# A change to a kernel

A Trainium2 kernel in raw Bass. Each change is traced through the code before it is run; then its result is given, and at the end why.

## The inputs

From the reference program:

~~~python
D_MODEL = 1024
BATCH = 1
SEQ = 512
DEPTH = 2
HEAD_DIM = 64
A_GROUPS = ((128, 1), (512, 4), (2048, 16))
A_HEADS_PER_GROUP = 4
A_N_GROUPS = len(A_GROUPS)
A_WIDTH = A_N_GROUPS * A_HEADS_PER_GROUP * HEAD_DIM
A_OUT = A_HEADS_PER_GROUP * HEAD_DIM
BLK = 128
B_CHUNK = 128
B_GROUPS = 4
B_WIDTH = 512
B_GROUP_DIM = B_WIDTH // B_GROUPS
C_WINDOWS = (2, 4, 8, 16)
C_GROUPS = len(C_WINDOWS)
C_WIDTH = 512
C_GROUP_DIM = C_WIDTH // C_GROUPS
N_BRANCH = 3
D_FF = 2816
EPS = 1e-6
Q_OFF = 0
K_OFF = Q_OFF + A_WIDTH
V_OFF = K_OFF + A_WIDTH
UB_OFF = V_OFF + A_WIDTH
VB_OFF = UB_OFF + B_WIDTH
C_OFF = VB_OFF + B_WIDTH
G_OFF = C_OFF + C_WIDTH
IN_WIDTH = G_OFF + N_BRANCH * D_MODEL
kernel_name = "hybrid_dilated_gmlp_pool_macaron"
_drawn_inputs = setup_inputs
def setup_inputs(seed: int = 0) -> dict:
    key = jax.random.key(seed)
    ks = jax.random.split(key, 32)
    f32 = jnp.float32
    nrm = lambda k, shape, fan_in: jax.random.normal(k, shape, f32) * (fan_in ** -0.5)
    gain = lambda k, shape: 1.0 + 0.05 * jax.random.normal(k, shape, f32)
    small = lambda k, shape: 0.01 * jax.random.normal(k, shape, f32)
    L = DEPTH
    return {
        "x": jax.random.normal(ks[0], (BATCH, SEQ, D_MODEL), f32),
        "ffn1_norm": gain(ks[1], (L, D_MODEL)),
        "ffn1_w_gate": nrm(ks[2], (L, D_MODEL, D_FF), D_MODEL),
        "ffn1_w_up": nrm(ks[3], (L, D_MODEL, D_FF), D_MODEL),
        "ffn1_w_down": nrm(ks[4], (L, D_FF, D_MODEL), D_FF),
        "mix_norm": gain(ks[5], (L, D_MODEL)),
        "w_in": nrm(ks[6], (L, D_MODEL, IN_WIDTH), D_MODEL),
        "b_gate": small(ks[7], (L, N_BRANCH * D_MODEL)),
        "b_ln_g": gain(ks[8], (L, B_WIDTH)),
        "b_ln_b": small(ks[9], (L, B_WIDTH)),
        "b_w_s": nrm(ks[10], (L, B_GROUPS, B_CHUNK, B_CHUNK), B_CHUNK),
        "b_b_s": gain(ks[11], (L, B_GROUPS, B_CHUNK)),
        "c_w": nrm(ks[12], (L, C_GROUPS, C_GROUP_DIM, C_GROUP_DIM), C_GROUP_DIM),
        "c_scale": gain(ks[13], (L, C_GROUPS, C_GROUP_DIM)),
        "w_proj_a": nrm(ks[14], (L, A_OUT, D_MODEL), A_OUT),
        "w_proj_b": nrm(ks[15], (L, B_WIDTH, D_MODEL), B_WIDTH),
        "w_proj_c": nrm(ks[16], (L, C_WIDTH, D_MODEL), C_WIDTH),
        "w_out": nrm(ks[17], (L, D_MODEL, D_MODEL), D_MODEL),
        "ffn2_norm": gain(ks[18], (L, D_MODEL)),
        "ffn2_w_gate": nrm(ks[19], (L, D_MODEL, D_FF), D_MODEL),
        "ffn2_w_up": nrm(ks[20], (L, D_MODEL, D_FF), D_MODEL),
        "ffn2_w_down": nrm(ks[21], (L, D_FF, D_MODEL), D_FF),
        "final_norm": gain(ks[22], (D_MODEL,)),
    }
def setup_inputs(seed=0):
    import zlib
    import numpy as np
    out = dict(_drawn_inputs(seed))
    spreads = {}
    factors = {'b_gate': 8.0,
     'b_ln_g': 4.196,
     'b_ln_b': 31.628,
     'b_b_s': 2.793,
     'c_scale': 2.969,
     'ffn2_norm': 3.483}
    for name, (base, spread) in spreads.items():
        noise = np.random.default_rng([zlib.crc32(name.encode()), seed]).standard_normal(out[name].shape)
        drawn = base * np.exp(spread * noise) if base else spread * noise
        out[name] = __import__('jax').numpy.asarray(drawn.astype(out[name].dtype))
    for name, factor in factors.items():
        out[name] = (out[name] * factor).astype(out[name].dtype)
    return out
~~~

## The kernel

This version passes the check below. Parts that the changes do not touch are left out, as marked.

~~~python
from contextlib import ExitStack, contextmanager
import concourse.bass as bass
from concourse import mybir
F32 = mybir.dt.float32
F32R = mybir.dt.float32r
BF16 = mybir.dt.bfloat16
I32 = mybir.dt.int32
ALU = mybir.AluOpType
ACT = mybir.ActivationFunctionType
P = 128
EPS = 1e-6
HEAD_DIM = 64
HEADS = 4
GROUPS = 3
WINDOW0 = 128
RES = 4
CHUNK = 128
POOL_WINDOWS = (2, 4, 8, 16)
PAD = 16
MASKED = -1e30
UNIT_K = 8
UNIT_N = 256
class Count:
    def __init__(self, start=0):
        self.base, self.local, self.outer = start, 0, []
    def next(self, n=1):
        self.local += n
        return self.base + self.local
    def now(self, more=0):
        return self.base + (self.local + more)
    def enter(self, i, per):
        self.outer.append((self.base, self.local))
        self.base, self.local = self.base + self.local + i * per, 0
    def leave(self, rounds, per):
        base, local = self.outer.pop()
        self.base, self.local = base, local + rounds * per
@contextmanager
def rounds(eng, n, counts, **per):
    with eng.Fori(0, n) as i:
        for name, c in counts.items():
            c.enter(i, per.get(name, 0))
        yield i
        wrong = {name: c.local for name, c in counts.items() if c.local != per.get(name, 0)}
        assert not wrong, wrong
    for name, c in counts.items():
        c.leave(n, per.get(name, 0))
def trunk(nc, x, ffn1_norm, ffn1_w_gate, ffn1_w_up, ffn1_w_down, mix_norm, w_in, b_gate, b_ln_g,
          b_ln_b, b_w_s, b_b_s, c_w, c_scale, w_proj_a, w_proj_b, w_proj_c, w_out, ffn2_norm,
          ffn2_w_gate, ffn2_w_up, ffn2_w_down, final_norm, out):
    DEPTH, D, FF = ffn1_w_gate.shape
    S = x.shape[1]
    KD = D // P
    KF = FF // P
    FF_UNITS = FF // UNIT_N
    D_PAIRS = D // UNIT_N
    TILES = S // P
    A_OUT = HEADS * HEAD_DIM
    A_WIDTH = GROUPS * A_OUT
    BW = b_ln_g.shape[1]
    KA, KB = A_OUT // P, BW // P
    Q_OFF, K_OFF, V_OFF = 0, A_WIDTH, 2 * A_WIDTH
    UB_OFF = 3 * A_WIDTH
    VB_OFF, C_OFF, G_OFF = UB_OFF + BW, UB_OFF + 2 * BW, UB_OFF + 3 * BW
    ATT = HEADS * RES
    KEYS = S + 2 * P
    QK_UNITS = ((0, 1), (2, 3), (4, 5))
    UNITS_PER_LAYER = 2 * (2 * FF_UNITS + D_PAIRS * 3) + 6 + GROUPS + 7 + 6 * D_PAIRS + D_PAIRS
    EV0, EV1 = 47, 47
    DOWN_K = [(k, min(k + UNIT_K, KF)) for k in range(0, KF, UNIT_K)]
    assert (S, D, TILES, RES, KD) == (4 * P, 8 * P, 4, 4, 8) and len(DOWN_K) == 3 and UNITS_PER_LAYER % 2 == 0
    assert FF % UNIT_N == 0 and D_PAIRS == 4 and BW == 2 * UNIT_N == S
    with ExitStack() as ctx:
        base = 16512
        def at(name, offset, cols, dt=F32):
            return nc.alloc_sbuf_tensor_at(name, [P, cols], dt, offset=base + offset)
        KB_ = 1024
# ... lines 77 to 91 left out
        M = 118 * KB_
# ... lines 93 to 106 left out
        CP = PAD + S
        c_pad = at("c_pad", M + 24 * KB_, 4 * CP)
        sums = [at(f"sums{s}", M + 36 * KB_ + s * 3 * KB_, CP) for s in range(2)]
# ... lines 110 to 134 left out
        T_FINAL = DEPTH * KD
        T_MIX = T_FINAL + KD
        T_FFN2 = T_MIX + DEPTH * KD
        T_BGATE = T_FFN2 + DEPTH * KD
        T_CSCALE = T_BGATE + DEPTH * 3 * KD
        N_VEC = T_CSCALE + DEPTH * KB
        assert N_VEC <= P
        TABLE_AT = 2 * S - P
        psum = [ctx.enter_context(nc.psum_tensor(f"psum{s}", [P, 2 * S], F32)) for s in range(2)]
        side = [ctx.enter_context(nc.psum_tensor(f"side{s}", [P, 2 * S], F32)) for s in range(2)]
        def sem(name):
            return ctx.enter_context(nc.semaphore(name))
# ... lines 147 to 198 left out
        SLOTS = 18
        MASK_STEPS = 1 + P // RES + (RES - 1) + 3 * RES
        OUT_DVE = ((0, 0, D), (2, 0, D), (3, 0, D // 2))
        OUT_ACT = ((1, 0, D), (3, D // 2, D))
        OUT_BANKS = (2, 1, 0, 1)
        def attended(s):
            if s in (0, 9) or not 0 < s < SLOTS:
                return None
            return s - 1 if s < 9 else s - 2
        def pair(t, d, n=2 * S):
            return t[:, bass.ds(d * (2 * S), n)]
        @block.sync
        def _(sp):
            counts = dict(split_made=Count())
            row = 0
            for vec in (ffn1_norm, final_norm, mix_norm, ffn2_norm, b_gate, c_scale):
                if len(vec.shape) == 1:
                    src = vec.rearrange("(k p) -> k p", p=P)
                elif len(vec.shape) == 2:
                    src = vec.rearrange("l (k p) -> (l k) p", p=P)
                else:
                    src = vec.rearrange("l k p -> (l k) p")
                sp.dma_start(vectors[row:row + src.shape[0], :], src).then_inc(vectors_loaded, 16)
                row += src.shape[0]
            def load(parts):
                slot = load.slot
                sp.wait_ge(split_made, counts["split_made"].next())
                n = sum(src.shape[2] for src in parts)
                dst = raw[slot][:, 0:UNIT_K * n].rearrange("p (k n) -> p k n", n=n)
                for c, src in reversed(list(enumerate(parts))):
                    w = src.shape[2]
                    sp.dma_start(dst[:, 0:src.shape[1], c * w:(c + 1) * w], src).then_inc(raw_loaded[slot], 16)
                load.slot = 1 - slot
            load.slot = 0
            def view(w, layer, col, n, k0=0, k1=None):
                src = w[bass.ds(layer, 1)].rearrange("a (k p) n -> p (a k) n", p=P)
                return src[:, k0:k1 or src.shape[1], bass.ds(col, n)]
            def load_ffn(layer, w_gate, w_up, w_down):
                with rounds(sp, FF_UNITS, counts, split_made=2) as i:
                    for w in (w_gate, w_up):
                        load([view(w, layer, i * UNIT_N, UNIT_N)])
                with rounds(sp, D_PAIRS // 2, counts, split_made=2 * len(DOWN_K)) as half:
                    for d in range(2):
                        for k0, k1 in DOWN_K:
                            load([view(w_down, layer, half * (2 * UNIT_N) + d * UNIT_N, UNIT_N, k0, k1)])
            with rounds(sp, DEPTH, counts, split_made=UNITS_PER_LAYER) as layer:
# ... lines 245 to 250 left out
                for jp in range(2):
                    for a in QK_UNITS:
                        views = [view(w_in, layer, (Q_OFF if c < GROUPS else K_OFF) + (c % GROUPS) * A_OUT + jp * P, P)
                                 for c in a]
                        if jp == 0 and a == QK_UNITS[2]:
                            load(views[0:1])
                            load(views[1:2])
                        else:
                            load(views)
                def load_merge(col):
                    for g in range(3):
                        load([view(w_in, layer, G_OFF + g * D + col, UNIT_N)])
                    for w in (w_proj_a, w_proj_b, w_proj_c):
                        load([view(w, layer, col, UNIT_N)])
                load_merge(0)
                with rounds(sp, D_PAIRS - 1, counts, split_made=6) as i:
# ... lines 267 to 276 left out
        def _(pool):
            def fill(t, c):
                nc.gpsimd.memset(t, c).then_inc(consts_made, 1)
# ... lines 280 to 311 left out
            for layer in range(DEPTH):
                pool.wait_ge(side_evacuated[1], 4 + layer * 3)
                nc.gpsimd.affine_select(out=w_sT[:, :], in_=w_sT[:, :], compare_op=ALU.is_ge, fill=0.0, base=0,
                                        pattern=[[0, KB], [1, CHUNK]], channel_multiplier=-1).then_inc(w_sT_made, 1)
        @block.tensor
        def _(pe):
            counts = {k: Count() for k in ("ev0", "ev1", "sv0", "sv1", "h", "acc", "act", "w_sT", "pooled",
                                           "vb", "p", "pT", "head", "y", "merged", "exp")}
            counts["unit"] = Count(2)
            pe_slot = [0]
            def begin(s):
                pe.wait_ge(evacuated[s], counts[f"ev{s}"].next())
                return psum[s]
            def begin_side(s):
                pe.wait_ge(side_evacuated[s], counts[f"sv{s}"].next())
                return side[s]
            def unit():
                pe.wait_ge(split_made, counts["unit"].next())
                slot = pe_slot[0]
                pe_slot[0] = 1 - slot
                return w_hi[slot], w_lo[slot]
            def columns(dst, w, x_hi, x_lo, ks, first, last, x_k0=0, need=None):
                whi, wlo = w
                order = [(c, k) for c in range(2) for k in ks]
                if need:
                    order = [(c, k) for part in (ks[:-2], ks[-2:]) for c in range(2) for k in part]
                for c, k in order:
                    o = dst[:, c * S:(c + 1) * S]
                    if c == 0 and need:
                        need(k)
                    if True:
                        a = slice(k * UNIT_N + c * P, k * UNIT_N + (c + 1) * P)
                        b = slice((x_k0 + k) * S, (x_k0 + k + 1) * S)
                        for n, (l, r) in enumerate(((whi, x_hi), (whi, x_lo), (wlo, x_hi))):
                            mm = nc.tensor.matmul(o, l[:, a], r[:, b], start=first and k == ks[0] and n == 0,
                                                  stop=last and k == ks[-1] and n == 2)
                return mm
            def part(dst, w, x_hi, x_lo, q0, q1):
                whi, wlo = w
                for q in range(q0, q1):
                    c, k, n = q // (3 * KD), q // 3 % KD, q % 3
                    l, r = ((whi, x_hi), (whi, x_lo), (wlo, x_hi))[n]
                    mm = nc.tensor.matmul(dst[:, c * S:(c + 1) * S], l[:, k * UNIT_N + c * P:k * UNIT_N + (c + 1) * P],
                                          r[:, k * S:(k + 1) * S], start=(k == 0 and n == 0), stop=(k == KD - 1 and n == 2))
                return mm
            def one_column(o, w):
                whi, wlo = w
                for k in range(KD):
                    for n, (l, r) in enumerate(((whi, h_hi), (whi, h_lo), (wlo, h_hi))):
                        mm = nc.tensor.matmul(o, l[:, k * P:(k + 1) * P], r[:, k * S:(k + 1) * S],
                                              start=(k == 0 and n == 0), stop=(k == KD - 1 and n == 2))
                return mm
            def need_h(k):
                if k % 2 == 0:
                    pe.wait_ge(h_ready, counts["h"].next())
            def norm_sums(by_token):
                pe.wait_ge(acc_ready, counts["acc"].next(1 + D_PAIRS))
                o = begin_side(0)
                for c in range(2):
                    mm = nc.tensor.matmul(o[:, 0:S], ones[:, :], acc[:, c * S:(c + 1) * S], start=(c == 0), stop=(c == 1))
                if by_token:
                    mm = token_sums(o, S)
                mm.then_inc(side_done[0], 1)
            def token_sums(o, at_col, n=2 * TILES):
                for t in range(n):
                    for c in range(2):
                        a = acc[:, c * S:(c + 1) * S]
                        a = a[:, t * P:(t + 1) * P] if t < TILES else \
                            a.rearrange("p (i r) -> p r i", r=RES)[:, t - TILES, :]
                        mm = nc.tensor.matmul(o[:, at_col + t:at_col + t + 1], a, ones[:, 0:1], start=(c == 0), stop=(c == 1))
                return mm
            def ffn():
                o = begin(0)
                columns(o, unit(), h_hi, h_lo, range(KD), True, True, need=need_h).then_inc(unit_done, 1)
                norm_sums(False)
                o = begin(1)
                columns(o, unit(), h_hi, h_lo, range(KD), True, True).then_inc(unit_done, 1)
                with rounds(pe, FF_UNITS - 1, counts, unit=2, ev0=1, ev1=1):
                    for s in range(2):
                        o = begin(s)
                        columns(o, unit(), h_hi, h_lo, range(KD), True, True).then_inc(unit_done, 1)
                counts["act"].next(FF_UNITS)
                with rounds(pe, D_PAIRS // 2, counts, unit=2 * len(DOWN_K), ev0=1, ev1=1):
                    for s in range(2):
                        o = begin(s)
                        for n, (k0, k1) in enumerate(DOWN_K):
                            pe.wait_ge(act_ready, counts["act"].now(k1 // 2 - FF_UNITS))
                            columns(o, unit(), act_hi, act_lo, range(k1 - k0), n == 0, n == len(DOWN_K) - 1,
                                    x_k0=k0).then_inc(unit_done, 1)
            pe.wait_ge(consts_made, 3)
            outs = (begin(0), begin(1), begin_side(0), begin_side(1))
            for t in range(TILES):
                pe.wait_ge(x_loaded[t], 16)
                for k in range(KD):
                    if t == 1 and k == KD - 1:
                        pe.wait_ge(side_evacuated[1], counts["sv1"].next())
                    col = (k % 2) * S + t * P
                    mm = nc.tensor.transpose(outs[k // 2][:, col:col + P], x_in[:, t * D + k * P:t * D + (k + 1) * P],
                                             ident[:, :])
                    if t == TILES - 1 and k % 2 == 1:
                        mm.then_inc(turned, 1)
                if t == 0:
                    pe.wait_ge(vectors_loaded, 16 * 6)
                    nc.tensor.transpose(side[1][:, TABLE_AT:TABLE_AT + N_VEC], vectors[0:N_VEC, :],
                                        ident[0:N_VEC, 0:N_VEC]).then_inc(side_done[1], 1)
            with rounds(pe, DEPTH, counts, unit=UNITS_PER_LAYER, ev0=EV0, ev1=EV1,
                        sv0=6 + ATT, sv1=3, h=3 * D_PAIRS, acc=3 * (1 + D_PAIRS), act=2 * FF_UNITS, w_sT=1, pooled=4,
                        vb=1, p=ATT, pT=ATT, head=ATT, y=2, merged=D_PAIRS, exp=0) as layer:
                ffn()
                o = begin(0)
                columns(o, unit(), h_hi, h_lo, range(KD), True, True, need=need_h).then_inc(unit_done, 1)
                norm_sums(True)
                pe.wait_ge(head_made, counts["head"].now(1))
                pe.wait_ge(params_loaded, 16 * 5 + layer * (16 * 5))
                o = begin_side(1)
                for g in range(KB):
                    mm = nc.tensor.transpose(o[:, g * P:(g + 1) * P], w_s[:, g * P:(g + 1) * P], ident[:, :])
                mm.then_inc(side_done[1], 1)
                o = begin(1)
                columns(o, unit(), h_hi, h_lo, range(KD), True, True).then_inc(unit_done, 1)
                def pool_out(s):
                    pe.wait_ge(pooled, counts["pooled"].next(2))
                    o = begin_side(s)
                    for c in range(2):
                        g = 2 * s + c
                        mm = nc.tensor.matmul(o[:, c * S:(c + 1) * S], cw[:, g * P:(g + 1) * P],
                                              c_pad[:, g * CP + PAD:(g + 1) * CP], start=True, stop=True)
                    mm.then_inc(side_done[s], 1)
                for u in range(2):
                    o = begin(u)
                    columns(o, unit(), h_hi, h_lo, range(KD), True, True).then_inc(unit_done, 1)
                    pool_out(u)
                def rows(s, n, x_of):
                    o = begin(s)
                    whi, wlo = unit()
                    for t in range(TILES):
                        d = o[:, t * UNIT_N:t * UNIT_N + n]
                        for k in range(KD):
                            b = slice(k * n, (k + 1) * n)
                            for m, (l, r) in enumerate(((h_hi, whi), (h_lo, whi), (h_hi, wlo))):
                                mm = nc.tensor.matmul(d, x_of(l[:, k * S:(k + 1) * S], t), r[:, b],
                                                      start=(k == 0 and m == 0), stop=(k == KD - 1 and m == 2))
                    mm.then_inc(unit_done, 1)
                natural = lambda a, t: a[:, t * P:(t + 1) * P]
                residue = lambda a, t: a.rearrange("p (i r) -> p r i", r=RES)[:, t, :]
                for u in range(2):
                    rows(u, UNIT_N, natural)
                for u in range(GROUPS):
                    rows(u % 2, UNIT_N, residue)
                    if u > 0:
                        s = u - 1
                        if u == 1:
                            pe.wait_ge(w_sT_made, counts["w_sT"].next())
                            pe.wait_ge(vb_ready, counts["vb"].next())
                        o = begin_side(s)
                        for c in range(2):
                            g = 2 * s + c
                            for t in range(TILES):
                                mm = nc.tensor.matmul(o[:, c * S + t * P:c * S + (t + 1) * P],
                                                      vb[:, t * BW + g * P:t * BW + (g + 1) * P],
                                                      w_sT[:, g * P:(g + 1) * P], start=True, stop=True)
                        mm.then_inc(side_done[s], 1)
                for s in (1, 0):
                    columns(begin(s), unit(), h_hi, h_lo, range(KD), True, True).then_inc(unit_done, 1)
                o = begin(1)
                for c in range(2):
                    one_column(o[:, c * S:(c + 1) * S], unit()).then_inc(unit_done, 1)
                def scores(n):
                    j, r = divmod(n, RES)
                    rows_ = slice((j % 2) * HEAD_DIM, (j % 2 + 1) * HEAD_DIM)
                    t = qk[j // 2]
                    o = begin_side(0)
                    col = 0
                    for g in range(GROUPS):
                        q, k = g * S + r * P, (GROUPS + g) * S
                        keys = t[rows_, k:k + S] if g == 0 else t[rows_, k + r * P:k + (r + 1) * P]
                        width = S if g == 0 else P
                        mm = nc.tensor.matmul(o[:, col:col + width], t[rows_, q:q + P], keys, start=True, stop=True)
                        col += width
                    mm.then_inc(side_done[0], 1)
                def transposes(n):
                    pe.wait_ge(p_made, counts["p"].next())
                    pe.wait_ge(head_made, counts["head"].next())
                    for c in range(KEYS // P):
                        mm = nc.tensor.transpose(side[1][:, c * P:(c + 1) * P], p_tile[n % 2][:, c * P:(c + 1) * P], ident[:, :])
                    mm.then_inc(pT_written, 1)
                def values(n):
                    j, r = divmod(n, RES)
                    pe.wait_ge(pT_made, counts["pT"].next())
                    out_rows = slice((j % 2) * HEAD_DIM, (j % 2 + 1) * HEAD_DIM)
                    o = side[1][out_rows, KEYS:KEYS + P]
                    for c in range(KEYS // P):
                        g, t = (0, c) if c < TILES else (c - TILES + 1, r)
                        col = t * A_WIDTH + g * A_OUT + j * HEAD_DIM
                        mm = nc.tensor.matmul(o, v[:, col:col + HEAD_DIM], pT[:, c * P:(c + 1) * P],
                                              start=(c == 0), stop=(c == KEYS // P - 1))
                    mm.then_inc(head_done, 1)
                pair_of = (0, 1, 0, 1, 0, 1)
                STEP = 3 * 2 * KD // 6
                for s in range(SLOTS):
                    m, third = divmod(s, 3)
                    this, after = attended(s), attended(s + 1)
                    if third == 0:
                        o = begin(pair_of[m])
                        w = unit()
                    if this is not None and after is not None:
                        scores(after)
                    start, end = 2 * STEP * third, 2 * STEP * (third + 1)
                    before, between = (STEP, STEP) if s < SLOTS - 1 else (STEP // 2, STEP - 2)
                    part(o, w, h_hi, h_lo, start, start + before)
                    if this is None:
                        if s == 0:
                            pe.wait_ge(side_evacuated[1], counts["sv1"].now(1))
                        pe.wait_ge(evacuated[1 - pair_of[m]], counts[f"ev{1 - pair_of[m]}"].now(1))
                        scores(after)
                    else:
                        transposes(this)
                    mm = part(o, w, h_hi, h_lo, start + before, start + before + between)
                    if third == 2 and s < SLOTS - 1:
                        mm.then_inc(unit_done, 1)
                    if this is not None:
                        values(this)
                part(o, w, h_hi, h_lo, start + before + between, end).then_inc(unit_done, 1)
                def project():
                    columns(begin(0), unit(), ya_hi, ya_lo, range(KA), True, True).then_inc(unit_done, 1)
                    columns(begin(1), unit(), yb_hi, yb_lo, range(KB), True, True).then_inc(unit_done, 1)
                    columns(begin(0), unit(), yc_hi, yc_lo, range(KB), True, True).then_inc(unit_done, 1)
                pe.wait_ge(head_made, counts["head"].now(1))
                pe.wait_ge(y_ready, counts["y"].next(2))
                project()
                with rounds(pe, D_PAIRS - 1, counts, unit=6, ev0=3, ev1=3):
                    for s in (1, 0, 1):
                        columns(begin(s), unit(), h_hi, h_lo, range(KD), True, True).then_inc(unit_done, 1)
                    project()
                counts["merged"].next(D_PAIRS)
                def need_merged(k):
                    if k % 2 == 0:
                        pe.wait_ge(merged_ready, counts["merged"].now(k // 2 + 1 - D_PAIRS))
                for s in OUT_BANKS:
                    o = begin(s) if s < 2 else begin_side(0)
                    columns(o, unit(), m_hi, m_lo, range(KD), True, True, need=need_merged).then_inc(unit_done, 1)
                ffn()
            def turn(t, k0, k1):
                o = (side + psum)[t]
                for k in range(k0, k1):
                    for m, h in enumerate((h_hi, h_lo)):
                        mm = nc.tensor.matmul(o[:, k * P:(k + 1) * P], h[:, k * S + t * P:k * S + (t + 1) * P],
                                              ident_r[:, :], start=(m == 0), stop=(m == 1))
                return mm
            pe.wait_ge(ident_r_made, 1)
            pe.wait_ge(h_ready, counts["h"].next(D_PAIRS - 1))
            for t in range(TILES - 1):
                begin_side(t) if t < 2 else begin(0)
                turn(t, 0, KD - 2)
            pe.wait_ge(acc_ready, counts["acc"].next(1 + D_PAIRS))
            token_sums(begin(1), 0, TILES).then_inc(sums_made, 1)
            pe.wait_ge(h_ready, counts["h"].next())
            for t in range(TILES - 1):
                turn(t, KD - 2, KD).then_inc(turned, 1)
            begin(1)
            turn(TILES - 1, 0, KD).then_inc(turned, 1)
        @block.scalar
        def _(act):
            counts = {k: Count(1) for k in ("ev0", "ev1", "se0", "se1")}
            counts |= {k: Count() for k in ("unit", "raw0", "raw1", "act", "sd0", "sd1", "ln", "yb", "neg",
                                            "pT_written", "head", "merged")}
            slot = [0]
            def split(k=UNIT_K, n=UNIT_N, parts=1):
                s = slot[0]
                slot[0] = 1 - s
                act.wait_ge(raw_loaded[s], counts[f"raw{s}"].next(16 * parts))
                act.wait_ge(unit_done, counts["unit"].now(2))
                nc.scalar.activation(w_hi[s][:, 0:k * n], raw[s][:, 0:k * n], ACT.Copy).then_inc(hi_made, 1)
            def taken(s):
                if s < 2:
                    act.wait_ge(evacuated[s], counts[f"ev{s}"].next())
                else:
                    act.wait_ge(side_evacuated[s - 2], counts[f"se{s - 2}"].next())
            def input_hi(gain, d):
                for c in range(2):
                    a = bass.ds(d * (2 * S) + c * S, S)
                    mm = nc.scalar.activation(h_hi[:, a], xT[:, a], ACT.Copy,
                                              scale=table[:, bass.ds(gain + 2 * d + c, 1)])
                mm.then_inc(h_hi_made, 1)
            def square(d, sq):
                nc.scalar.activation(sq[:, :], pair(xT, d), ACT.Square).then_inc(sq_made, 1)
            def residual(gain, d, s):
                taken(s)
                square(d, us)
                input_hi(gain, d)
            def root(cols=None):
                counts["sd0"].next()
                act.wait_ge(side_evacuated[0], counts["se0"].next())
                if cols is not None:
                    nc.scalar.activation(cols, cols, ACT.Sqrt)
                nc.scalar.activation(rstd[:, :], rstd[:, :], ACT.Sqrt).then_inc(std_made, 1)
            def step(k=UNIT_K, n=UNIT_N, parts=1):
                split(k, n, parts)
                counts["unit"].next()
            widths = [k1 - k0 for k0, k1 in DOWN_K]
            def ffn(layer, gain, last):
                def inner(first, k_next=UNIT_K):
                    split()
                    counts["unit"].next()
                    if first:
                        root()
                    split(k_next)
                    counts["unit"].next()
                    act.wait_ge(evacuated[0], counts["ev0"].next())
                    nc.scalar.activation(gs[:, :], gs[:, :], ACT.Silu).then_inc(silu_made, 1)
                    counts["ev1"].next()
                def inner_hi(i):
                    act.wait_ge(act_made, counts["act"].next())
                    nc.scalar.activation(pair(act_hi, i), us[:, :], ACT.Copy).then_inc(act_hi_made, 1)
                inner(True)
                inner_hi(0)
                with rounds(act, FF_UNITS - 2, counts, unit=2, raw0=16, raw1=16, ev0=1, ev1=1, act=1) as i:
                    inner(False)
                    inner_hi(i + 1)
                inner(False, widths[0])
                inner_hi(FF_UNITS - 1)
                for d in range(D_PAIRS):
                    for n in range(3):
                        end = d == D_PAIRS - 1 and n == 2
                        if end and last:
                            with act.If(layer < DEPTH - 1):
                                split()
                        else:
                            split(UNIT_K if end else widths[(n + 1) % 3])
                        counts["unit"].next()
                    residual(gain, d, d % 2)
            for t in range(TILES):
                act.dma_start(x_in[:, t * D:(t + 1) * D], x[0, t * P:(t + 1) * P, :]).then_inc(x_loaded[t], 16)
            act.wait_ge(side_done[1], counts["sd1"].next())
            nc.scalar.activation(table[:, 0:N_VEC], side[1][:, TABLE_AT:TABLE_AT + N_VEC],
                                 ACT.Copy).then_inc(side_evacuated[1], 1)
            act.wait_ge(side_evacuated[1], counts["se1"].next())
            for d in range(D_PAIRS):
                taken(d)
                input_hi(T_FFN1, d)
                if d == 0:
                    split()
                else:
                    square(d - 1, squares[d - 1])
            square(D_PAIRS - 1, squares[D_PAIRS - 1])
            with rounds(act, DEPTH, counts, unit=UNITS_PER_LAYER, raw0=8 * UNITS_PER_LAYER + 16 * 2,
                        raw1=8 * UNITS_PER_LAYER + 16 * 3, ev0=EV0, ev1=EV1, se0=6 + ATT, act=2 * FF_UNITS,
                        sd0=5 + ATT, sd1=3, ln=1, yb=2, neg=ATT, pT_written=ATT, head=ATT, merged=D_PAIRS) as layer:
# ... lines 660 to 670 left out
                act.wait_ge(side_done[1], counts["sd1"].next())
                nc.scalar.activation(w_sT[:, :], side[1][:, 0:KB * P], ACT.Copy).then_inc(side_evacuated[1], 1)
                step()
                counts["ev1"].next()
                def pool_hi(s):
                    act.wait_ge(side_done[s], counts[f"sd{s}"].next())
                    if s == 0:
                        counts["se0"].next()
                    for c in range(2):
                        g = 2 * s + c
                        mm = nc.scalar.activation(yc_hi[:, g * S:(g + 1) * S], side[s][:, c * S:(c + 1) * S], ACT.Copy,
                                                  scale=table[:, bass.ds(T_CSCALE + layer * KB + g, 1)])
                    mm.then_inc(yc_hi_made, 1)
# ... lines 684 to 698 left out
                def gating_hi(s):
                    act.wait_ge(yb_made, counts["yb"].next())
                    nc.scalar.activation(pair(yb_hi, s), gs[:, :], ACT.Copy).then_inc(yb_hi_made, 1)
                act.wait_ge(ln_var_made, counts["ln"].next())
                nc.scalar.activation(ln_rs, ln_rs, ACT.Sqrt).then_inc(ln_std_made, 1)
                for u in range(GROUPS):
                    step(parts=1 if u < GROUPS - 1 else 2)
                    act.wait_ge(unit_done, counts["unit"].now(2))
                    for t in range(TILES):
# ... lines 708 to 725 left out
                def head_hi(n):
                    j, r = divmod(n, RES)
                    rows_ = slice((j % 2) * HEAD_DIM, (j % 2 + 1) * HEAD_DIM)
                    act.wait_ge(head_done, counts["head"].next())
                    dst = ya_hi[rows_, (j // 2) * S:(j // 2 + 1) * S].rearrange("p (i r) -> p r i", r=RES)[:, r, :]
                    nc.scalar.activation(dst, side[1][rows_, KEYS:KEYS + P],
                                         ACT.Copy).then_inc(ya_hi_made, 1)
                def sigmoids(g, s, col):
                    act.wait_ge(evacuated[s], counts[f"ev{s}"].next())
                    for c in range(2):
                        mm = nc.scalar.activation(gate[g][:, c * S:(c + 1) * S], gate[g][:, c * S:(c + 1) * S], ACT.Sigmoid,
                                                  bias=table[:, bass.ds(col + (g * KD + c), 1)])
                    mm.then_inc(gate_made, 1)
                def exponential(n):
                    act.wait_ge(neg_max_made, counts["neg"].next())
                    nc.scalar.activation(p_tile[n % 2][:, :], p_tile[n % 2][:, :], ACT.Exp, bias=neg_max[:, n % 2:n % 2 + 1],
                                         accum_out=row_sum[:, n % 2:n % 2 + 1]).then_inc(exp_made, 1)
                bias_col = T_BGATE + layer * (3 * KD)
                next_unit = [dict(parts=2), dict(parts=2), {}, {}, {}, dict(k=KA)]
                for s in range(SLOTS):
# ... lines 746 to 758 left out
                    if attended(s) is not None:
                        act.wait_ge(pT_written, counts["pT_written"].next())
                        nc.scalar.activation(pT[:, :], side[1][:, 0:KEYS], ACT.Copy).then_inc(pT_made, 1)
                    if attended(s + 1) is not None and not (third == 1 and m > 3):
                        exponential(attended(s + 1))
                head_hi(ATT - 1)
                counts["unit"].next()
                def project(d, col):
                    step(KB)
                    sigmoids(2, 1, col)
                    step(KB)
                    step()
                    counts["ev0"].next(2)
                    counts["ev1"].next()
                    act.wait_ge(merged_made, counts["merged"].next())
                    nc.scalar.activation(pair(m_hi, d), gate[0][:, :], ACT.Copy).then_inc(merged_hi_made, 1)
                project(0, bias_col)
                with rounds(act, D_PAIRS - 1, counts, unit=6, raw0=48, raw1=48, ev0=3, ev1=3, merged=1) as i:
                    col = bias_col + i * 2 + 2
                    for g in range(3):
                        step(KA if g == 2 else UNIT_K)
                        if g < 2:
                            sigmoids(g, 1 - g % 2, col)
                    project(i + 1, col)
                for d, s in enumerate(OUT_BANKS):
                    step()
                    residual(layer * KD + T_FFN2, d, s)
                ffn(layer, layer * KD + (T_FFN1 + KD), True)
            act.wait_ge(evacuated[1], counts["ev1"].next())
            nc.scalar.activation(norm_cols, norm_cols, ACT.Sqrt).then_inc(std_made, 1)
            act.wait_ge(rstd_made, 1 + 3 * DEPTH)
            for n, (t, c0, c1) in enumerate(OUT_ACT):
                act.wait_ge(turned, D_PAIRS + t + 1)
                nc.scalar.activation(x_out[:, t * D + c0:t * D + c1], (side + psum)[t][:, c0:c1], ACT.Copy,
                                     scale=norm_cols[:, t:t + 1]).then_inc(out_made[1], 1)
                act.wait_ge(out_made[1], n + 1)
                act.dma_start(out[0, t * P:(t + 1) * P, c0:c1], x_out[:, t * D + c0:t * D + c1]).then_inc(stored, 16)
        @block.vector
        def _(dve):
# ... lines 798 to 802 left out
            def side_out(s, ins):
                ins.then_inc(side_evacuated[s], 1)
                return counts[f"se{s}"].next()
            def chain(ins):
                ins.then_inc(dve_step, 1)
                dve.wait_ge(dve_step, counts["step"].next())
            def split(k=UNIT_K, n=UNIT_N):
                s = slot[0]
                slot[0] = 1 - s
                dve.wait_ge(hi_made, counts["hi"].next())
                a = slice(0, k * n)
                nc.vector.tensor_tensor(w_lo[s][:, a], raw[s][:, a], w_hi[s][:, a].bitcast(F32),
                                        ALU.subtract).then_inc(split_made, 1)
            def step(k=UNIT_K, n=UNIT_N):
                split(k, n)
                done()
            def done():
                dve.wait_ge(unit_done, counts["unit"].next() + 2)
            def evac(s, ins):
                ins.then_inc(evacuated[s], 1)
                return counts[f"ev{s}"].next()
            rstd2 = rstd[:, :].unsqueeze(1).broadcast_to([P, 2, S])
            def two(t):
                return t.rearrange("p (c s) -> p c s", s=S)
            def scaled(dst, s):
                return nc.vector.tensor_tensor(dst, two(psum[s][:, :]), rstd2, ALU.mult)
            def residual(scale, gain, d, s):
                take(scale, d, s)
                add_squares(us)
                input_lo(gain, d)
            def take(scale, d, s):
                x_, src = pair(xT, d), (psum + side)[s][:, :]
                if scale is None:
                    i_ = nc.vector.tensor_copy(x_, src)
                else:
                    i_ = nc.vector.scalar_tensor_tensor(x_, src, scale, x_, ALU.mult, ALU.add)
                if s < 2:
                    v_ = evac(s, i_)
                    dve.wait_ge(evacuated[s], v_)
                else:
                    v_ = side_out(s - 2, i_)
                    dve.wait_ge(side_evacuated[s - 2], v_)
            def input_lo(gain, d):
                dve.wait_ge(h_hi_made, counts["h_hi"].next())
                for c in range(2):
                    a = bass.ds(d * (2 * S) + c * S, S)
                    i_ = nc.vector.scalar_tensor_tensor(h_lo[:, a], xT[:, a], table[:, bass.ds(gain + 2 * d + c, 1)],
                                                        h_hi[:, a].bitcast(F32), ALU.mult, ALU.subtract)
                i_.then_inc(h_ready, 1)
            def add_squares(sq):
                dve.wait_ge(sq_made, counts["sq"].next())
                dve.wait_ge(acc_ready, counts["acc"].now())
                nc.vector.tensor_tensor(acc[:, :], acc[:, :], sq[:, :], ALU.add).then_inc(acc_ready, 1)
                counts["acc"].next()
            def clear_acc():
                nc.vector.memset(acc[:, :], 0.0).then_inc(acc_ready, 1)
                counts["acc"].next()
            def inverse_root(by_token):
                dve.wait_ge(side_done[0], counts["side0"].next())
                if by_token:
                    nc.vector.tensor_scalar(norm_cols, side[0][:, S:S + 2 * TILES], 1.0 / D, EPS, ALU.mult, ALU.add)
                side_out(0, nc.vector.tensor_scalar(rstd[:, :], side[0][:, 0:S], 1.0 / D, EPS, ALU.mult, ALU.add))
                dve.wait_ge(std_made, counts["std"].next())
                if by_token:
                    nc.vector.reciprocal(norm_cols, norm_cols)
                nc.vector.reciprocal(rstd[:, :], rstd[:, :]).then_inc(rstd_made, 1)
                dve.wait_ge(rstd_made, counts["rstd"].next())
            def ffn(layer, gain, last):
                def inner(i, first=False, k_next=UNIT_K):
# ... lines 872 to 882 left out
                    nc.vector.tensor_tensor(pair(act_lo, i), us[:, :], pair(act_hi, i).bitcast(F32),
                                            ALU.subtract).then_inc(act_ready, 1)
                inner(0, True)
                with rounds(dve, FF_UNITS - 2, counts, unit=2, hi=2, ev0=1, ev1=1, silu=1, act_hi=1) as i:
                    inner(i + 1)
# ... lines 888 to 890 left out
                for d in range(D_PAIRS):
                    for n in range(3):
                        end = d == D_PAIRS - 1 and n == 2
                        if end and last:
                            with dve.If(layer < DEPTH - 1):
                                split()
                        else:
                            split(UNIT_K if end else widths[(n + 1) % 3])
                        if n == 2:
                            done()
                        else:
                            counts["unit"].next()
                    residual(0.5, gain, d, d % 2)
# ... lines 904 to 916 left out
            def take_first(d):
                dve.wait_ge(turned, d + 1)
                take(None, d, d)
# ... lines 920 to 930 left out
            with rounds(dve, DEPTH, counts, unit=UNITS_PER_LAYER, hi=UNITS_PER_LAYER, ev0=EV0, ev1=EV1, step=chained,
# ... lines 932 to 949 left out
                def yc_lo_part(s):
                    dve.wait_ge(yc_hi_made, counts["yc_hi"].next())
                    for c in range(2):
                        g = 2 * s + c
                        i_ = nc.vector.scalar_tensor_tensor(yc_lo[:, g * S:(g + 1) * S], side[s][:, c * S:(c + 1) * S],
                                                            table[:, bass.ds(T_CSCALE + layer * KB + g, 1)],
                                                            yc_hi[:, g * S:(g + 1) * S].bitcast(F32), ALU.mult, ALU.subtract)
                    side_out(s, i_)
                for u in range(2):
                    if u == 0:
                        split()
                        inverse_root(True)
                        for i in range(4):
                            nc.vector.memset(c_pad[:, i * CP:i * CP + PAD], 0.0)
# ... lines 964 to 972 left out
                for u in range(2):
# ... lines 974 to 980 left out
                    yc_lo_part(u)
                    counts[f"side{u}"].next()
                for u in range(2):
                    split()
# ... lines 985 to 1009 left out
                def gating(s):
                    dve.wait_ge(side_done[s], counts[f"side{s}"].next())
                    if s == 0:
                        dve.wait_ge(gelu_made, counts["gelu"].next(2))
                    g4 = gs[:, :].rearrange("p (g b t) -> p g b t", g=2, t=CHUNK)
                    v_ = side_out(s, nc.vector.tensor_tensor(
                        g4, side[s][:, :].rearrange("p (g b t) -> p g b t", g=2, t=CHUNK),
                        bias_s[:, 2 * s * CHUNK:2 * (s + 1) * CHUNK].rearrange("p (g t) -> p g t", t=CHUNK)
                        .unsqueeze(2).broadcast_to([P, 2, TILES, CHUNK]), ALU.add))
# ... lines 1019 to 1032 left out
                def take_qk(jp, chunk, s, c):
                    d_ = qk[jp][:, chunk * S:(chunk + 1) * S].rearrange("p (r i) -> p i r", r=RES)
                    s_ = psum[s][:, c * S:(c + 1) * S].rearrange("p (i r) -> p i r", r=RES)
                    return nc.vector.scalar_tensor_tensor(d_, s_, HEAD_DIM ** -0.5 if chunk < GROUPS else 1.0, rstd_i,
                                                          ALU.mult, ALU.mult)
                step()
# ... lines 1039 to 1048 left out
                def head_lo(n):
                    j, r = divmod(n, RES)
                    rows_ = slice((j % 2) * HEAD_DIM, (j % 2 + 1) * HEAD_DIM)
                    dve.wait_ge(ya_hi_made, counts["head"].next())
                    a = slice((j // 2) * S, (j // 2 + 1) * S)
                    nc.vector.tensor_tensor(ya_lo[rows_, a].rearrange("p (i r) -> p r i", r=RES)[:, r, :],
                                            side[1][rows_, KEYS:KEYS + P],
                                            ya_hi[rows_, a].rearrange("p (i r) -> p r i", r=RES)[:, r, :].bitcast(F32),
                                            ALU.subtract).then_inc(head_made, 1)
                def score_max(n):
                    dve.wait_ge(side_done[0], counts["side0"].next())
                    b = slice(n % 2, n % 2 + 1)
                    r = n % RES
                    nc.vector.memset(small[:, 126:127], 0.0)
                    v_ = side_out(0, nc.vector.tensor_tensor_reduce(
                        p_tile[n % 2][:, :], side[0][:, 0:KEYS], masks[:, r * KEYS:(r + 1) * KEYS],
                        1.0, 3 * MASKED, ALU.add, ALU.max, row_max[:, b]))
                    dve.wait_ge(side_evacuated[0], v_)
                    nc.vector.tensor_scalar(neg_max[:, b], row_max[:, b], -1.0, None, ALU.mult).then_inc(neg_max_made, 1)
                def normalise(n):
                    b = slice(n % 2, n % 2 + 1)
                    dve.wait_ge(exp_made, counts["exp"].next())
                    chain(nc.vector.reciprocal(row_inv[:, b], row_sum[:, b]))
                    nc.vector.tensor_scalar(p_tile[n % 2][:, :], p_tile[n % 2][:, :], row_inv[:, b], None,
                                            ALU.mult).then_inc(p_made, 1)
                def take_gate(g, s):
                    evac(s, scaled(two(gate[g][:, :]), s))
                dve.wait_ge(mask_step, MASK_STEPS)
                def take_unit(m):
                    done()
                    if m < 3:
                        a = QK_UNITS[m]
                        take_qk(1, a[0], m % 2, 0)
                        evac(m % 2, take_qk(1, a[1], m % 2, 1))
                    else:
                        take_gate(m - 3, m % 2)
                for s in range(SLOTS):
# ... lines 1086 to 1092 left out
                    if third == 0:
                        split(UNIT_K if m < 5 else KA)
                        if m > 0 and attended(s) is not None:
                            take_unit(m - 1)
# ... lines 1097 to 1119 left out
                with rounds(dve, D_PAIRS - 1, counts, unit=6, hi=6, ev0=3, ev1=3, step=1, gate=3, merged=1) as i:
                    for g in range(3):
                        step(KA if g == 2 else UNIT_K)
                        if g == 0:
                            dve.wait_ge(merged_ready, counts["merged"].now())
# ... lines 1125 to 1127 left out
                for d, s in enumerate(OUT_BANKS):
                    step()
                    residual(1.0, layer * KD + T_FFN2, d, s)
                ffn(layer, layer * KD + (T_FFN1 + KD), True)
            dve.wait_ge(sums_made, 1)
            evac(1, nc.vector.tensor_scalar(norm_cols[:, 0:TILES], psum[1][:, 0:TILES], 1.0 / D, EPS, ALU.mult, ALU.add))
# ... lines 1134 to 1136 left out
            for t, c0, c1 in OUT_DVE:
                dve.wait_ge(turned, D_PAIRS + t + 1)
                nc.vector.tensor_scalar(x_out[:, t * D + c0:t * D + c1], (side + psum)[t][:, c0:c1], norm_cols[:, t:t + 1],
                                        None, ALU.mult).then_inc(out_made[0], 1)
_INS = ["x", "ffn1_norm", "ffn1_w_gate", "ffn1_w_up", "ffn1_w_down", "mix_norm", "w_in", "b_gate", "b_ln_g",
        "b_ln_b", "b_w_s", "b_b_s", "c_w", "c_scale", "w_proj_a", "w_proj_b", "w_proj_c", "w_out", "ffn2_norm",
        "ffn2_w_gate", "ffn2_w_up", "ffn2_w_down", "final_norm"]
def kernel(**inputs):
# ... lines 1145 to 1150 left out
    for name in _INS:
        a = _np.ascontiguousarray(inputs[name])
        arrays[f"in_{name}_dram"] = a
        args.append(nc.dram_tensor(f"in_{name}_dram", a.shape, _mybir.dt.from_np(a.dtype), kind="ExternalInput").ap())
    shape = inputs["x"].shape
    out = nc.dram_tensor("out_0_dram", shape, _mybir.dt.float32, kind="ExternalOutput").ap()
# ... lines 1157 to 1160 left out
~~~

## The check

Each version is built for the chip and then run in the instruction-level simulator with its race detector on. The run must end, and the outputs must be finite and agree with the reference within bounds. A version can fail by a data race, a semaphore race, a deadlock, NaN or inf, wrong values, a read of memory that it has not written, or a refusal by the build. The simulator fills memory that was never written with NaN and refuses most reads of bytes that still belong to an earlier tile.

## Change 1, to the kernel above

~~~diff
--- before.py
+++ after.py
@@ -486,6 +486,9 @@
                         q, k = g * S + r * P, (GROUPS + g) * S
                         keys = t[rows_, k:k + S] if g == 0 else t[rows_, k + r * P:k + (r + 1) * P]
                         width = S if g == 0 else P
+                        rows2 = slice((1 - j % 2) * HEAD_DIM, (2 - j % 2) * HEAD_DIM)
+                        keys2 = t[rows2, k:k + S] if g == 0 else t[rows2, k + r * P:k + (r + 1) * P]
+                        nc.tensor.matmul(o[:, col:col + width], t[rows2, q:q + P], keys2, start=True, stop=True)
                         mm = nc.tensor.matmul(o[:, col:col + width], t[rows_, q:q + P], keys, start=True, stop=True)
                         col += width
                     mm.then_inc(side_done[0], 1)
~~~

### Trace

1. The diff has one hunk, in `scores(n)` on the tensor queue. `rows2` names the other 64 partitions, `keys2` the same key columns on them. One extra matmul per group goes to `o[:, col:col + width]` with `start=True, stop=True`, ahead of the existing one. It touches `side[0]` (both of its banks) and `qk[j // 2]`. No semaphore, pool or loop count changes.

2. Indices. For n = 0: j = 0, r = 0, `rows_` = 0:64, `rows2` = 64:128. For n = 5: j = 1, r = 1, `rows_` = 64:128, `rows2` = 0:64. For n = 15: j = 3, r = 3, `rows2` = 0:64. Both operands start at partition 0 or 64, so they agree. Shapes are K = 64, M = 128, N = 512, then 128 and 128. Output columns are 0:512, 512:640 and 640:768, and each stays inside one 2 KiB bank. The operands are legal.

3. Are the bytes of `rows2` written before the read? `take_qk` writes `qk[jp][:, chunk * S:(chunk + 1) * S]` over all 128 partitions, so one vector instruction fills both heads of the pair. The tensor queue waits before `scores(0)` at s = 0 and before `scores(8)` at s = 9 with `pe.wait_ge(evacuated[1 - pair_of[m]], ...now(1))`. The instructions whose completion covers `rows_` also write `rows2`. No new unwritten read appears; dtypes and columns match the old operands.

4. Is `side[0]` free when the extra matmul writes? It follows `o = begin_side(0)`, which waits on `side_evacuated[0]`. `score_max` raises that semaphore after `tensor_tensor_reduce` has read `side[0][:, 0:KEYS]`. The new writes come after that wait, so reader and new writer are ordered.

5. Is the reader on the other side covered? Only the last matmul carries `mm.then_inc(side_done[0], 1)`, and `mm` is still the `rows_` product of g = 2. The Trainium skill's TensorE page says matmuls complete in program order, so `score_max` cannot read ahead of any of the six. The count stays one per call.

6. Does the stray product change the value? The g = 0 extra writes columns 0:512 of bank 0, then the `rows_` matmul with `start=True` clears the written bits of that bank and overwrites. In bank 1 the g = 1 result occupies 512:640; the g = 2 extra clears the bank's bits but not data, and writes only 640:768. The g = 1 product is already complete as a single-matmul group, so nothing later accumulates on it. If the two writes are serial, the values are those of the `rows_` product.

7. Are the two writes serial? The extra matmul occupies array rows 64:128 when j = 0, and the old one rows 0:64; these are two row tiles of one 64-row tiling. The skill's PSUM page states that different row tiles cannot access the same PSUM bank at the same time and that software must synchronise them. It reports `PSUM_COLLISION` for two such TensorE writes to one bank × quadrant at four or more fp32 columns.

8. Does queue order close this? The TensorE page describes matmuls of different row groups running concurrently, starting about 4 ns apart. Completion in program order does not separate their writes. Between the two calls there is no `wait_ge`, and neither matmul increments anything the other waits for. At g = 0 both write bank 0 on all four quadrants, 512 columns wide.

9. Did the passing code already have this? Within one old `scores` call all three matmuls use the same `rows_`. Between n = 3 (rows 0:64) and n = 4 (rows 64:128), `begin_side(0)` waits for the evacuation of the earlier scores. So the printed attention code kept row tiles apart in `side[0]`; the extra matmul breaks that. At g = 1, the tile changes again from `rows_` back to `rows2` in bank 1, then twice more through g = 2.

10. Neighbours: `part` writes the `psum` tensors and `transposes` writes `side[1]`, which are other banks. `values` uses all 128 contraction rows. No further conflict arises.

11. Forecast. Waits, counts, operands and final values close under serial execution. The standing fault is the unsynchronised pair of row tiles in one bank, met first at `scores(0)` and repeated on every call. A bank conflict is expected; the remaining doubt is whether the detector treats same-queue matmuls as ordered, in which case the overwrite by `start=True` would leave a pass.

Verdict before the run: it fails with a data race (chance of passing: 35 in 100).

### Result

The version failed with a data race.

~~~text
PsumBankConflict: PSUM bank conflict (core 0): PE WRITE(side0) and the earlier PE WRITE(side0) both use PSUM bank 4, partitions 0-31, and nothing orders them: the earlier instruction is PE instruction #2486 and engine PE is only synchronized with PE instructions through #2477. PSUM collision: two Tensor Engine matmuls from different row tiles (stationary operands at SBUF partitions 64 and 0, tiling mode 64x128) write the same PSUM bank quadrant (partitions 0-127 and 0-127) without ordering. The PE array runs different row tiles of one tiling mode concurrently; on trn2 this is NRT error 1004 (PSUM_COLLISION) at 4 or more fp32 columns per matmul and silently wrong sums at 1-2 columns.
Prior Instruction I-2368 :  PE Matmult wait:S[side_evacuated0]>=R[PE_tmp_2365] out=[dt.float32@side0_set:[[1024, 128], [1, 512]]] in=[dt.float32@qk0_87_set+198144:[[3072, 64], [1, 512]], dt.float32@qk0_87_set+196608:[[3072, 64], [1, 128]]] start_tensor_calc=True stop_tensor_calc=True tile_size=(64, 128) tile_position=(64, 0) 
Current Instruction I-2369 :  PE Matmult out=[dt.float32@side0_set:[[1024, 128], [1, 512]]] in=[dt.float32@qk0_87_set+1536:[[3072, 64], [1, 512]], dt.float32@qk0_87_set:[[3072, 64], [1, 128]]] start_tensor_calc=True stop_tensor_calc=True tile_size=(64, 128) tile_position=(0, 0) 
~~~

## Trying a fix

Steps 7 to 9 found it: I-2368 (stationary at partition 64) and I-2369 (partition 0) are the g = 0 `rows2` and `rows_` products of `scores(0)`, both in `side0`, PSUM bank 4. A completion wait must separate them; grouping all `rows2` products first needs one.

~~~diff
--- before.py
+++ after.py
@@ -145,4 +145,5 @@
         def sem(name):
             return ctx.enter_context(nc.semaphore(name))
+        stray_done = sem("stray_done")
         x_loaded = [sem(f"x_loaded{t}") for t in range(TILES)]
         vectors_loaded = sem("vectors_loaded")
@@ -319,4 +320,5 @@
                                            "vb", "p", "pT", "head", "y", "merged", "exp")}
             counts["unit"] = Count(2)
+            counts["stray"] = Count()
             pe_slot = [0]
             def begin(s):
@@ -417,5 +419,5 @@
             with rounds(pe, DEPTH, counts, unit=UNITS_PER_LAYER, ev0=EV0, ev1=EV1,
                         sv0=6 + ATT, sv1=3, h=3 * D_PAIRS, acc=3 * (1 + D_PAIRS), act=2 * FF_UNITS, w_sT=1, pooled=4,
-                        vb=1, p=ATT, pT=ATT, head=ATT, y=2, merged=D_PAIRS, exp=0) as layer:
+                        vb=1, p=ATT, pT=ATT, head=ATT, y=2, merged=D_PAIRS, exp=0, stray=ATT) as layer:
                 ffn()
                 o = begin(0)
@@ -482,14 +484,16 @@
                     t = qk[j // 2]
                     o = begin_side(0)
-                    col = 0
-                    for g in range(GROUPS):
-                        q, k = g * S + r * P, (GROUPS + g) * S
-                        keys = t[rows_, k:k + S] if g == 0 else t[rows_, k + r * P:k + (r + 1) * P]
-                        width = S if g == 0 else P
-                        rows2 = slice((1 - j % 2) * HEAD_DIM, (2 - j % 2) * HEAD_DIM)
-                        keys2 = t[rows2, k:k + S] if g == 0 else t[rows2, k + r * P:k + (r + 1) * P]
-                        nc.tensor.matmul(o[:, col:col + width], t[rows2, q:q + P], keys2, start=True, stop=True)
-                        mm = nc.tensor.matmul(o[:, col:col + width], t[rows_, q:q + P], keys, start=True, stop=True)
-                        col += width
+                    rows2 = slice((1 - j % 2) * HEAD_DIM, (2 - j % 2) * HEAD_DIM)
+                    for half in (rows2, rows_):
+                        col = 0
+                        for g in range(GROUPS):
+                            q, k = g * S + r * P, (GROUPS + g) * S
+                            keys = t[half, k:k + S] if g == 0 else t[half, k + r * P:k + (r + 1) * P]
+                            width = S if g == 0 else P
+                            mm = nc.tensor.matmul(o[:, col:col + width], t[half, q:q + P], keys, start=True, stop=True)
+                            col += width
+                        if half is rows2:
+                            mm.then_inc(stray_done, 1)
+                            pe.wait_ge(stray_done, counts["stray"].next())
                     mm.then_inc(side_done[0], 1)
                 def transposes(n):
~~~

The wait on `stray_done` follows the last `rows2` product, and matmuls complete in order, so all three have landed before the first `rows_` product. `begin_side(0)` still separates successive calls. The new count must match: `scores` runs 16 times a layer, which is `stray=ATT`. The awaited increment precedes the wait on the same queue, so no cycle arises. One extra semaphore and one loop count are the remaining, small risks. Chance of passing: 93 in 100.

The patched version passed the check.

The run confirms that the wait on `stray_done` removes the conflict and that the final values remain those of the `rows_` products; the patched version was not run on a chip. The patch cures the fault and keeps all three added products. It gives up their place directly ahead of each group's own product, and overlap between the two sets. "A completion wait must separate them" is too strong: separate banks would also do.

## Why change 1 failed

Different row tiles of one tiling mode that write one PSUM bank and quadrant need synchronisation that queue order does not give; the Trainium skill's PSUM page leaves it to software. In the passing kernel one call uses only `rows_`, and `begin_side(0)` separates calls.

A chip would meet this fault too: the PSUM page records error 1004 for such writes at four or more fp32 columns, and here there are 512. This kernel on a chip: not run.

The trace in hindsight. The forecast was right. Steps 7 and 8 decided it.

The last sentence of step 9 is false as a count. At g = 1 the queue does go from `rows_` back to `rows2`, but the `rows_` product before it wrote columns 0:512, the other bank, so that change is no conflict; and three more changes follow through g = 2, not two. Within the second bank the order is `rows2`, `rows_`, `rows2`, `rows_`: three changes, the first from `rows2` to `rows_`.

The result settles step 11's doubt "whether the detector treats same-queue matmuls as ordered": for different row tiles of one tiling mode that write one bank and quadrant it does not. The failing run stopped before the later pairs of g = 1 and g = 2, and of later calls. The patched version's pass bears out step 6: once the writes are serial, the `rows_` product stands.

To carry over. When a matmul with a contraction of 64 rows or fewer is added beside another, compare the start partitions of their stationary operands and their PSUM banks. Different row tiles of one tiling mode writing one bank and quadrant need synchronisation or separate banks, even on the same TensorE queue.
